# A change to a kernel

A Trainium2 kernel in raw Bass. Each change is traced through the code before it is run; then its result is given, and at the end why.

## The inputs

From the reference program:

~~~python
D_MODEL = 1024
BATCH = 1
SEQ = 256
DEPTH = 2
N_MIXERS = 4
NORM_EPS = 1e-6
Q_BLOCK = 128
ROPE_THETA = 10000.0
FFN_HIDDEN = -(-(8 * D_MODEL // 3) // 256) * 256
HEAD_DIM = 64
NSA_HEADS = D_MODEL // HEAD_DIM
NSA_GROUPS = 4
NSA_CMP_STRIDE = 16
NSA_CMP_LEN = 2 * NSA_CMP_STRIDE
NSA_CMP_HIDDEN = 4 * HEAD_DIM
NSA_SEL_LEN = 64
NSA_N_SEL = 16
NSA_N_LOCAL = 2
NSA_WINDOW = 512
NSA_IN = NSA_HEADS * HEAD_DIM + 6 * NSA_GROUPS * HEAD_DIM + 3 * NSA_HEADS
MLA_HEADS = D_MODEL // 64
MLA_Q_LORA = 3 * D_MODEL // 8
MLA_KV_LORA = D_MODEL // 4
MLA_NOPE = 64
MLA_ROPE = 32
MLA_V = 64
MLA_IN = MLA_Q_LORA + MLA_KV_LORA + MLA_ROPE
RET_HEADS = D_MODEL // 256
RET_QK = 256
RET_V = 2 * RET_QK
RET_CHUNK = 128
RET_IN = 2 * RET_HEADS * RET_QK + 2 * RET_HEADS * RET_V
SSD_INNER = 2 * D_MODEL
SSD_HEADDIM = 64
SSD_HEADS = SSD_INNER // SSD_HEADDIM
SSD_GROUPS = 4
SSD_STATE = 128
SSD_CONV = 4
SSD_CHUNK = 128
SSD_CONV_CH = SSD_INNER + 2 * SSD_GROUPS * SSD_STATE
~~~

The reference program's inputs, by name, type and shape:

~~~text
x: float32 [1, 256, 1024]
c: float32 [1, 1024]
positions: int32 [1, 256]
ada_w: float32 [2, 1024, 6144]
ada_b: float32 [2, 6144]
norm_mix: float32 [2, 1024]
norm_ffn: float32 [2, 1024]
ffn_w_in: float32 [2, 1024, 5632]
ffn_w_out: float32 [2, 2816, 1024]
nsa_w_in: float32 [1, 1024, 2608]
nsa_q_norm: float32 [1, 64]
nsa_k_norm: float32 [1, 3, 64]
nsa_cmp_pe: float32 [1, 2, 32, 64]
nsa_cmp_w1: float32 [1, 2, 2048, 256]
nsa_cmp_w2: float32 [1, 2, 256, 64]
nsa_w_out: float32 [1, 1024, 1024]
mla_w_in: float32 [1, 1024, 672]
mla_q_a_norm: float32 [1, 384]
mla_kv_a_norm: float32 [1, 256]
mla_w_q_b: float32 [1, 384, 1536]
mla_w_kv_b: float32 [1, 256, 2048]
mla_q_norm: float32 [1, 96]
mla_k_norm: float32 [1, 96]
mla_w_out: float32 [1, 1024, 1024]
ret_w_in: float32 [0, 1024, 6144]
ret_gn_w: float32 [0, 2048]
ret_w_out: float32 [0, 2048, 1024]
ssd_w_in: float32 [0, 1024, 5152]
ssd_conv_w: float32 [0, 4, 3072]
ssd_conv_b: float32 [0, 3072]
ssd_dt_bias: float32 [0, 32]
ssd_a_log: float32 [0, 32]
ssd_d: float32 [0, 32]
ssd_norm: float32 [0, 2048]
ssd_w_out: float32 [0, 2048, 1024]
~~~

## The kernel

This version passes the check below. Parts that the changes do not touch are left out, as marked.

~~~python
from contextlib import ExitStack
import numpy as np
import concourse.bass as bass
from concourse import mybir
F32 = mybir.dt.float32
F32R = mybir.dt.float32r
BF16 = mybir.dt.bfloat16
I32 = mybir.dt.int32
ACT = mybir.ActivationFunctionType
ALU = mybir.AluOpType
X = mybir.AxisListType.X
P = 128
S = 256
T = S // P
D = 1024
KD = D // P
# ... lines 17 to 20 left out
H = 16
DH = 64
G = 4
R = H // G
STRIDE = 16
CLEN = 32
NCMP = S // STRIDE - 1
# ... lines 28 to 31 left out
QL, KVL, ROT, NOPE = 384, 256, 32, 64
DQ = NOPE + ROT
QU = R * DQ
MLA_IN = QL + KVL + ROT
FH = 2816
HU = 256
FU = FH // HU
FK = FH // P
NSEG = 12
RING = 4
# ... lines 42 to 52 left out
OUT0 = GATE0 + 2
UP0 = OUT0 + 8
DOWN0 = UP0 + 4 * FU
IN1 = DOWN0 + FK
INB1 = IN1 + 4
KVB1 = INB1 + 2
QB1 = KVB1 + 4
OUT1 = QB1 + 8
UP1 = OUT1 + 8
DOWN1 = UP1 + 4 * FU
END = DOWN1 + FK
NSA_UNITS = {KVC0: 1024, KVS0: 1536, KVW0: 2048, QA0: 0, QB0: 512}
UNIT_EMPTIED = ["act"] * 8 + ["dve"] * (2 + FU + 2) + ["act"] * 10 + ["dve"] * (2 + FU + 2)
U_KVC, U_KVS, U_KVW, U_CMPK, U_QA, U_CMPV, U_QB, U_GATE = range(8)
U_OUT0, U_UP0 = 8, 10
U_DOWN0 = U_UP0 + FU
# ... lines 69 to 71 left out
U_OUT1 = U_QB1 + 4
U_UP1 = U_OUT1 + 2
U_DOWN1 = U_UP1 + FU
# ... lines 75 to 78 left out
T_H0 = _batches(4, "st")
T_KVC = _batches(2, "act")
T_SC = _batches(1, "act")
T_K = _batches(4, "act")
# ... lines 83 to 87 left out
T_HF0 = _batches(4, "st")
T_HID0 = _batches(FU, "st")
T_H1 = _batches(4, "st")
T_CQ = _batches(3, "st")
# ... lines 92 to 95 left out
T_HF1 = _batches(4, "st")
T_HID1 = _batches(FU, "st")
def count_before(owners, n, who):
    return sum(o == who for o in owners[:n])
def stationary_number(batch):
    return count_before(TP_EMPTIED, batch, "st")
def trunk(nc, x_in, c_in, positions, ada_w, ada_b, norm_mix, norm_ffn, ffn_w_in, ffn_w_out,
# ... lines 103 to 106 left out
    with ctx:
        def sb(name, shape, dt, stack=ctx):
            return stack.enter_context(nc.sbuf_tensor(name, shape, dt))
        def sem(name):
            return ctx.enter_context(nc.semaphore(name))
# ... lines 112 to 117 left out
        st_hi = sb("st_hi", [P, KD, S], F32R)
        st_lo = sb("st_lo", [P, KD, S], F32R)
        gate_rows = sb("gate_rows", [P, 2, D], F32)
        scratch = sb("scratch", [P, 2 * D], F32)
        tfull = sb("tfull", [P, 2, 512], F32)
# ... lines 123 to 128 left out
        gain_cols = sb("gain_cols", [P, 4, KD], F32)
        ada_cols = sb("ada_cols", [P, NSEG, KD], F32)
        scale_cols = sb("scale_cols", [P, 4, KD], F32)
# ... lines 132 to 134 left out
        lat_gains = sb("lat_gains", [P, 5], F32)
# ... lines 136 to 142 left out
        stat = sb("stat", [P, 8, 32], F32)
# ... lines 144 to 147 left out
        lin = [ctx.enter_context(nc.psum_tensor(f"lin{n}", [P, 512], F32)) for n in range(4)]
        tp = [ctx.enter_context(nc.psum_tensor(f"tp{n}", [P, 512], F32)) for n in range(2)]
        sc = [ctx.enter_context(nc.psum_tensor(f"sc{n}", [P, 512], F32)) for n in range(2)]
        score = [sc[0], sc[1], lin[2], lin[3]]
        CMP_BANKS = [lin[2], lin[3], lin[0], lin[1]]
# ... lines 153 to 188 left out
            q1_t = sb("q1_t", [P, H, S], F32, mla)
            k1_t = sb("k1_t", [P, H, S], F32, mla)
# ... lines 191 to 203 left out
        landed = [sem(f"landed{n}") for n in range(RING)]
        hi_ready = sem("hi_ready")
        lo_ready = sem("lo_ready")
        slot_used = sem("slot_used")
        unit_empty_act = sem("unit_empty_act")
        unit_empty_dve = sem("unit_empty_dve")
        unit_empty = {"act": unit_empty_act, "dve": unit_empty_dve}
        tp_filled = sem("tp_filled")
# ... lines 212 to 218 stand in the diff
        ada_bias = [sem(f"ada_bias{n}") for n in range(2)]
        ada_used = sem("ada_used")
        acc_zero = sem("acc_zero")
        acc_dve = sem("acc_dve")
        acc_pool = sem("acc_pool")
        ada_red = sem("ada_red")
# ... lines 225 to 230 stand in the diff
        cond_ready = sem("cond_ready")
# ... lines 232 to 236 left out
        resid = sem("resid")
# ... lines 238 to 409 left out
        def _(pool):
            steps = [0]
            def link(ins):
                steps[0] += 1
                ins.then_inc(pool_step, 1)
                pool.wait_ge(pool_step, steps[0])
# ... lines 416 to 448 left out
            for seg in range(2, NSEG):
# ... lines 450 to 454 left out
                for kt in range(KD):
# ... lines 456 to 460 left out
                    add = nc.gpsimd.tensor_tensor(acc, acc, chunk, ALU.add)
# ... lines 462 to 465 left out
            for u in (0, 2):
                pool.wait_ge(q_scaled, u + 1)
                v = q_tok[:, :, QU * u:QU * u + QU].rearrange("p t (h d) -> p t h d", h=R)
                link(rotate(nc.gpsimd, link, scratch[:, 512:1024], v[:, :, :, NOPE:DQ], R, q_factors))
                pool.sem_inc(q_rotated, 1)
        @block.scalar
# ... lines 472 to 477 stand in the diff
                act.wait_ge(act_step, steps[0])
            def high(s, i=None, landed_at=None):
                if s % 2 == 0:
                    b = s // 2
                    act.wait_ge(landed[b % RING], LANDED[b] if landed_at is None else landed_at)
                if s >= RING or i is not None:
                    act.wait_ge(slot_used, at(i, s - RING + 1, 8))
                nc.scalar.activation(part_of(w_hi, s), raw_part(s), ACT.Copy).then_inc(hi_ready, 1)
            def high_to(n):
                while made[0] < n:
                    high(made[0])
# ... lines 489 to 506 stand in the diff
            def attention(n_items, item0, tp0, prob_b, prob_tb):
                for n in range(n_items + 2):
                    if n < n_items:
# ... lines 510 to 512 left out
                        if n >= 3:
                            act.wait_ge(tp_filled, tp0 + n - 2)
                        for t in range(T):
                            w = (t + 1) * P
                            c0 = t * P
                            e = nc.scalar.activation(
                                prob_b[:, n % 3, c0:c0 + w], score[n % 4][:, c0:c0 + w], ACT.Exp,
                                bias=nmax[:, n % 4, t:t + 1],
# ... lines 521 to 527 left out
            def feed_forward(up, down, unit0, tp0):
                def unit(u, i=None):
                    for q in range(4):
                        s = up + 4 * u + 4 + q
                        b = s // 2
                        if q == 2 and (u > 0 or i is not None):
                            batch = tp0 + u - 1
                            act.wait_ge(tp_filled, at(i, batch + 1, 2))
                            nc.scalar.activation(hid_hi[:, bass.ds(at(i, (u - 1) * 512, 1024), 512)],
                                                 tp[batch % 2][:], ACT.Copy).then_inc(st_high, 1)
                        stride = 32
                        if i is not None or s < down:
                            lv = at(i, LANDED[b], stride)
                        else:
                            lv = LANDED[b]
                        high(s, i, lv)
                    act.wait_ge(slot_used, at(i, up + 4 * u + 4, 8))
                    for t in range(T):
                        nc.scalar.activation(silu_a[:, u % 2, t, :], lin[2 * ((unit0 + u) % 2) + t][:, 0:HU],
                                             ACT.Silu).then_inc(silu_ready, 1)
                unit(0)
                with act.Fori(0, (FU - 3) // 2) as i:
                    unit(1, i)
                    unit(2, i)
                unit(FU - 2)
                unit(FU - 1)
# ... lines 554 to 560 stand in the diff
            act.wait_ge(cond_landed, 32)
            nc.scalar.activation(cond[:], cond[:], ACT.Silu).then_inc(cond_ready, 1)
# ... lines 563 to 574 stand in the diff
                for t in range(T):
                    ev = nc.scalar.activation(dst[:, t, c0:c0 + n], lin[2 * (unit % 2) + t][:, 0:n], ACT.Copy)
                ev.then_inc(unit_empty_act, 1)
            def blocks_high(b):
                act.wait_ge(a_full, b + 1)
                nc.scalar.activation(a_hi[:].rearrange("p m c -> p (m c)"), scratch[:], ACT.Copy).then_inc(a_high, 1)
            def compressed_hidden(b, unit, s_end):
                high_to(s_end + 4)
# ... lines 583 to 589 stand in the diff
                act.wait_ge(tp_filled, T_KVC + b + 1)
                nc.scalar.activation(kv_t[:, b, :], tp[(T_KVC + b) % 2][:], ACT.Copy).then_inc(tp_empty_act, 1)
                act.wait_ge(tp_empty_act, b + 1)
                for odd in range(2):
                    src = kv_t[64 * odd:64 * odd + 64, b, :].rearrange("p (j s) -> p j s", j=2)
                    act.dma_start(z[0:64, b, odd::2, :], src).then_inc(z_done, 16)
                    act.dma_start(z[64:128, b, odd::2, 0:S - 1], src[:, :, 1:S]).then_inc(z_done, 16)
# ... lines 597 to 609 left out
            for b in range(2):
                for m in range(2):
                    batch = T_K + 2 * b + m
# ... lines 613 to 619 left out
            for t in range(T):
                act.wait_ge(cmp_maxed, t + 1)
                nc.scalar.activation(tfull[:, t, :], tfull[:, t, :], ACT.Exp).then_inc(cmp_exped, 1)
            for t in range(T):
                act.wait_ge(tp_filled, T_PC + t + 1)
                nc.scalar.activation(probc_t[:, t, :], tp[(T_PC + t) % 2][:], ACT.Copy).then_inc(tp_empty_act, 1)
# ... lines 626 to 639 stand in the diff
                unit_done(s_end)
# ... lines 641 to 645 left out
            act.wait_ge(unit_empty_act, count_before(UNIT_EMPTIED, U_IN1 + 2, "act"))
            for n, (c0, w) in enumerate(((0, QL), (QL, KVL), (QL + KVL, ROT))):
                for t in range(T):
                    at0 = (2 * n + t) * QL if n < 2 else 4 * QL + t * ROT
                    nc.scalar.activation(scratch[:, at0:at0 + w],
# ... lines 651 to 657 stand in the diff
                unit_done(KVB1 + u + 1)
# ... lines 659 to 665 left out
            def heads_copied(batch, j, dst, which):
                act.wait_ge(tp_filled, batch + 1)
                nc.scalar.activation(dst[0:DQ, 2 * j:2 * j + 2, :].rearrange("p h s -> p (h s)"),
                                     tp[batch % 2][0:DQ, :], ACT.Copy,
                                     scale=qk_gain_cols[0:DQ, which:which + 1]).then_inc(tp_empty_act, 1)
            for u in range(4):
                high_to(QB1 + 2 * u + 2 + 4)
                unit_done(QB1 + 2 * u + 2)
                for t in range(T):
                    bank = lin[2 * ((U_QB1 + u) % 2) + t][:, 0:QU]
# ... lines 676 to 686 left out
            act.wait_ge(tp_filled, T_P1)
# ... lines 688 to 697 stand in the diff
            steps = [0]
            made = [0]
            counts = {"scaled": 0, "st": 0, "root": 0, "squares": 0, "resid": 0, "red": 0, "item": 0,
                      "step": 0}
            def link(ins):
                steps[0] += 1
                ins.then_inc(dve_step, 1)
                dve.wait_ge(dve_step, steps[0])
# ... lines 706 to 709 left out
            def low_to(n):
                while made[0] < n:
                    low(made[0])
                    made[0] += 1
            def reciprocal_roots(n, widths):
# ... lines 715 to 725 left out
                for _ in range(3):
                    link(nc.vector.scalar_tensor_tensor(a, y, -0.5, y, ALU.mult, ALU.mult))
# ... lines 728 to 761 stand in the diff
                nc.vector.tensor_tensor(lo, tp[batch % 2][:], hi.bitcast(F32), ALU.subtract).then_inc(st_ready, 1)
            def ada_columns(seg):
                counts["red"] += 1
                dve.wait_ge(ada_red, seg + 1)
                nc.vector.tensor_copy(ada_cols[:, seg, :], sc[seg % 2][:, 0:KD]).then_inc(ada_out, 1)
            def ada_row(seg, row):
                dve.wait_ge(ada_red, seg + 1)
                nc.vector.tensor_copy(gate_rows[:, row, 0:512], sc[0][:])
                nc.vector.tensor_copy(gate_rows[:, row, 512:D], sc[1][:]).then_inc(ada_out, 1)
            def modulation(norm, scale_seg):
# ... lines 772 to 794 stand in the diff
                link(nc.vector.tensor_tensor(squares_buf, src, src, ALU.mult))
                return nc.vector.tensor_reduce(stat[:, 0, n_cols:n_cols + groups], squares_buf, X, ALU.add)
            def attention(n_items, tp0, prob_tb, emit_step, finish_step=lambda k: None,
                          before=lambda n: None):
                for n in range(n_items + R + 3):
                    before(n)
                    if n < n_items:
# ... lines 802 to 804 left out
                        bank = score[n % 4]
# ... lines 806 to 808 left out
                    if 2 <= n < n_items + 2 and TP_EMPTIED[tp0 + n - 2] == "dve":
                        b = tp0 + n - 2
                        dve.wait_ge(tp_filled, b + 1)
                        nc.vector.tensor_copy(prob_tb[:, (n - 2) % 2, 0:3 * P],
                                              tp[b % 2][:, 0:3 * P]).then_inc(tp_empty_dve, 1)
                    if n >= 2 * R and n % R == 0:
# ... lines 815 to 821 stand in the diff
                        s = up + 4 * u + 4 + q
                        if q == 2 and (u > 0 or i is not None):
                            batch = tp0 + u - 1
                            dve.wait_ge(st_high, at(i, st0 + u, 2))
                            cols = bass.ds(at(i, (u - 1) * 512, 1024), 512)
                            nc.vector.tensor_tensor(hid_lo[:, cols], tp[batch % 2][:],
                                                    hid_hi[:, cols].bitcast(F32),
                                                    ALU.subtract).then_inc(st_ready, 1)
                        low(s, i)
                    for t in range(T):
                        dve.wait_ge(silu_ready, at(i, silu0 + T * u + t + 1, 2 * T))
                        ins = nc.vector.tensor_tensor(hid[:, u % 2, t, :], silu_a[:, u % 2, t, :],
                                                      lin[2 * ((unit0 + u) % 2) + t][:, HU:2 * HU], ALU.mult)
                    ins.then_inc(unit_empty_dve, 1)
                silu0 = counts["silu"] if "silu" in counts else 0
                unit(0)
# ... lines 838 to 845 stand in the diff
                made[0] = down + 4
                low_to(down + 5)
                counts["st"] = st0 + FU - 1
                low_from_tp(tp0 + FU - 1, hid_hi[:, (FU - 1) * 512:FU * 512], hid_lo[:, (FU - 1) * 512:FU * 512])
# ... lines 850 to 857 left out
            for bits in (7, 8, 8):
                scale = 2.0 ** (bits - 1 - np.floor(np.log2(left)))
# ... lines 860 to 885 left out
            for a in range(2 * KD):
                seg, kt = divmod(a, KD)
# ... lines 888 to 890 left out
                dve.wait_ge(landed[b % RING], 16 * (b // RING + 1))
                if a > 0:
                    dve.wait_ge(ada_used, a)
                nc.vector.scalar_tensor_tensor(ada_acc[:, seg, :], raw_half(a), cond[:, kt:kt + 1],
                                               ada_acc[:, seg, :], ALU.mult, ALU.add).then_inc(ada_used, 1)
            dve.wait_ge(small_in, N_SMALL)
            link(nc.vector.tensor_scalar(nsa_gains[:, 0:1], nsa_gains[:, 0:1], float(DH ** -0.5), None, ALU.mult))
            normalise_x()
# ... lines 899 to 906 stand in the diff
                    sq = qsq[:, t * 256:(t + 1) * 256].rearrange("p (g d) -> p g d", g=G)
                    link(group_norm(src, t * G, G, DH, sq))
                reciprocal_roots(T * G, [(T * G, DH)])
                for t in range(T):
                    for u in range(2):
                        src = proj[:, t, c0:c0 + G * DH].rearrange("p (g d) -> p g d", g=G)
                        dst = kdup_o[:, b, t * 512:(t + 1) * 512].rearrange("p (g u d) -> p g u d", g=G, u=2)
# ... lines 914 to 939 left out
            def normed_queries(half_of):
# ... lines 941 to 946 left out
                for t in range(T):
                    src = proj[:, t, c0:c0 + D // 2].rearrange("p (h d) -> p h d", d=DH)
# ... lines 949 to 956 left out
            blocks(0)
# ... lines 958 to 963 stand in the diff
            low_to(20)
            blocks_low()
            low_to(24)
# ... lines 967 to 972 stand in the diff
            nc.vector.memset(k_odd[0:64], 0.0)
# ... lines 974 to 988 left out
            dve.wait_ge(tp_filled, T_KC + 1)
            for u in range(2):
                half_p = slice(64 * u, 64 * u + 64)
# ... lines 992 to 999 stand in the diff
                mx = cstat[:, t, :]
# ... lines 1001 to 1060 left out
            def odd_heads(u):
                batch = T_Q1 + 2 * u + 1
                dve.wait_ge(tp_filled, batch + 1)
                nc.vector.tensor_scalar(q1_t[0:DQ, R * u + 2:R * u + 4, :].rearrange("p h s -> p (h s)"),
                                        tp[batch % 2][0:DQ, :], qk_gain_cols[0:DQ, 0:1], None,
                                        ALU.mult).then_inc(tp_empty_dve, 1)
            def output_low(batch0):
                for m in range(4):
# ... lines 1069 to 1098 stand in the diff
            reciprocal_roots(6, [(2, QL), (2, KVL), (2, ROT)])
            for n, (c0, w) in enumerate(((0, QL), (QL, KVL), (QL + KVL, ROT))):
                for t in range(T):
# ... lines 1102 to 1110 stand in the diff
            link(nc.vector.tensor_scalar(qk_gain_cols[:, 0:1], qk_gain_cols[:, 0:1], float(DQ ** -0.5), None,
                                         ALU.mult))
# ... lines 1113 to 1170 left out
            def output_weights(n):
                if n % R == 1 and n < H:
                    low_to(OUT1 + n // R + 1)
# ... lines 1174 to 1190 stand in the diff
            def three(bank, a_h, a_l, w_h, w_l, first, last):
                nc.tensor.matmul(bank, a_h, w_h, start=first, stop=False)
                nc.tensor.matmul(bank, a_h, w_l, start=False, stop=False)
                return nc.tensor.matmul(bank, a_l, w_h, start=False, stop=last)
            def wait_unit(unit, i=None):
# ... lines 1196 to 1198 left out
                pe.wait_ge(unit_empty[who], at(i, count_before(UNIT_EMPTIED, unit - 1, who), 2))
# ... lines 1200 to 1253 left out
            def reduce_columns(seg):
                wait_acc(seg)
                for k in range(KD):
                    ins = nc.tensor.matmul(sc[seg % 2][:, k:k + 1], ada_acc[:, seg % 2, k * P:(k + 1) * P],
                                           ones[:, 0:1], start=True, stop=True)
                ins.then_inc(ada_red, 1)
            def reduce_row(seg):
                wait_acc(seg)
                for n in range(2):
                    ins = nc.tensor.matmul(sc[n][:], ones[:], ada_acc[:, seg % 2, 512 * n:512 * n + 512],
                                           start=True, stop=True)
                ins.then_inc(ada_red, 1)
            def attention(n_items, item0, tp0, step0, q_of, k_of, v_of, prob_b, prob_tb,
                          before=lambda n: None):
                for n in range(n_items + 3):
# ... lines 1269 to 1284 left out
                    if n >= 3:
# ... lines 1286 to 1290 left out
                        bank = lin[step % 2]
# ... lines 1292 to 1295 left out
                        nc.tensor.matmul(bank[:, lo:lo + DH], pt[:, P:2 * P], v_of(i, 0), start=True, stop=False)
                        ins = nc.tensor.matmul(bank[:, lo:lo + DH], pt[:, 2 * P:3 * P], v_of(i, 1),
# ... lines 1298 to 1304 stand in the diff
                    for q in range(4):
                        s = up + 4 * u + q
                        pe.wait_ge(lo_ready, at(i, s + 1, 8))
                        for j in range(2):
                            k = 2 * q + j
                            if j == 0 and u == 0 and i is None:
                                pe.wait_ge(st_ready, st_h + q + 1)
# ... lines 1312 to 1318 left out
                def hidden(u, i=None):
                    batch = tp0 + u
# ... lines 1321 to 1327 left out
                    ins.then_inc(tp_filled, 1)
                one(0)
# ... lines 1330 to 1356 stand in the diff
            transposed_x(T_H0)
# ... lines 1358 to 1367 left out
            for b in range(2):
# ... lines 1369 to 1382 stand in the diff
                                           sc_t[:, (2 * b + k) * P:(2 * b + k + 1) * P], w2[:, b, k, :],
# ... lines 1384 to 1390 left out
            for part in range(2):
                next_tokens()
                for m in range(2 * part, 2 * part + 2):
                    transposes(T_Q + m, [proj[:, t, k * P:(k + 1) * P] for k in (2 * m, 2 * m + 1)
# ... lines 1395 to 1402 stand in the diff
                                 cmp_mask[:, t, :].unsqueeze(1).broadcast_to([P, 2, H // 2 * CP]),
# ... lines 1404 to 1441 left out
                return proj[:, t, c0:c0 + DH]
# ... lines 1443 to 1460 stand in the diff
            transposes(T_CQ, [proj1[:, t, k * P:(k + 1) * P] for k in (3, 4) for t in range(T)])
            transposes(T_CQ + 1, [proj1[:, t, k * P:(k + 1) * P] for k in (0, 1) for t in range(T)])
            transposes(T_CQ + 2, [proj1[:, t, 2 * P:3 * P] for t in range(T)])
            pe.wait_ge(*emptied(T_CQ))
            for u in range(4):
                unit(U_KVB1 + u, KVB1 + u, [[3, 4]], 512, stationary)
            pe.wait_ge(*emptied(T_CQ + 2))
# ... lines 1468 to 1484 left out
            pe.wait_ge(ada_out, 11)
            attention(H, 2 * H, T_P1, 8,
                      lambda n, t: q1_t[:, n, t * P:(t + 1) * P],
                      lambda n, tiles: k1_t[:, n, 0:tiles * P],
                      lambda n, t: v_tok[:, t, n, :], prob1, prob1_t)
# ... lines 1490 to 1497 stand in the diff
        'nsa_w_in', 'nsa_q_norm', 'nsa_k_norm', 'nsa_cmp_pe', 'nsa_cmp_w1', 'nsa_cmp_w2', 'nsa_w_out',
# ... lines 1499 to 1514 left out
~~~

## The check

Each version is built for the chip and then run in the instruction-level simulator with its race detector on. The run must end, and the outputs must be finite and agree with the reference within bounds. A version can fail by a data race, a semaphore race, a deadlock, NaN or inf, wrong values, a read of memory that it has not written, or a refusal by the build. The simulator fills memory that was never written with NaN and refuses most reads of bytes that still belong to an earlier tile.

## Change 1, to the kernel above

~~~diff
--- before.py
+++ after.py
@@ -212,7 +212,6 @@
         tp_empty_act = sem("tp_empty_act")
         tp_empty_dve = sem("tp_empty_dve")
         tp_empty = {"act": tp_empty_act, "dve": tp_empty_dve}
-        t_scaled = sem("t_scaled")
         st_high = sem("st_high")
         st_ready = sem("st_ready")
         ada_landed = [sem(f"ada_landed{n}") for n in range(ARING)]
@@ -225,6 +224,8 @@
         ada_out = sem("ada_out")
         consts = sem("consts")
         inv_ready = sem("inv_ready")
+        half_done = sem("half_done")
+        scales_ready = sem("scales_ready")
         squares = sem("squares")
         xn_ready = sem("xn_ready")
         cond_landed = sem("cond_landed")
@@ -472,6 +473,7 @@
         def _(act):
             steps = [0]
             made = [0]
+            scaled_count = [0]
             def link(ins):
                 steps[0] += 1
                 ins.then_inc(act_step, 1)
@@ -489,18 +491,38 @@
                     made[0] += 1
             def unit_done(s_end):
                 act.wait_ge(slot_used, s_end)
-            def squares_of_x(update):
+            def squares_of_x(k, n):
                 for t in range(T):
-                    if update == 0:
+                    if k == 0:
                         act.wait_ge(x_in_done, 16)
                     else:
-                        act.wait_ge(resid, update)
-                    nc.scalar.activation(scratch[:, t * D:(t + 1) * D], x[:, t, :], ACT.Square,
-                                         accum_out=stat[:, 0, t:t + 1]).then_inc(squares, 1)
-            def high_from_tfull(k0, nk, n_scaled):
-                act.wait_ge(t_scaled, n_scaled + 1)
-                nc.scalar.activation(st_hi[:, k0:k0 + nk, :], tfull[:, n_scaled % 2, 0:nk * S].rearrange(
+                        act.wait_ge(resid, 4 * (k - 1) + 2 * n + t + 1)
+                    nc.scalar.activation(scratch[:, (2 * n + t) * 512:(2 * n + t + 1) * 512],
+                                         x[:, t, 512 * n:512 * n + 512], ACT.Square,
+                                         accum_out=stat[:, 0, 2 * n + t:2 * n + t + 1]).then_inc(squares, 1)
+            def scaled_high(batch, k0, nk, scale, shift=None):
+                m = stationary_number(batch)
+                parity = scaled_count[0] % 2
+                scaled_count[0] += 1
+                act.wait_ge(tp_filled, batch + 1)
+                if m >= 2:
+                    act.wait_ge(st_ready, m - 1)
+                for k in range(nk):
+                    src = tp[batch % 2][:, k * S:(k + 1) * S]
+                    dst = tfull[:, parity, k * S:(k + 1) * S]
+                    if shift is None:
+                        ins = nc.scalar.activation(dst, src, ACT.Copy, scale=scale[:, k:k + 1])
+                    else:
+                        ins = nc.scalar.activation(dst, src, ACT.Identity, scale=scale[:, k:k + 1],
+                                                   bias=shift[:, k:k + 1])
+                link(ins)
+                nc.scalar.activation(st_hi[:, k0:k0 + nk, :], tfull[:, parity, 0:nk * S].rearrange(
                     "p (k s) -> p k s", k=nk), ACT.Copy).then_inc(st_high, 1)
+            def modulated(norm, batch0, shift_seg):
+                act.wait_ge(scales_ready, norm + 1)
+                for m in range(4):
+                    scaled_high(batch0 + m, 2 * m, 2, scale_cols[:, norm, 2 * m:2 * m + 2],
+                                ada_cols[:, shift_seg, 2 * m:2 * m + 2])
             def high_from_tp(batch, dst):
                 act.wait_ge(tp_filled, batch + 1)
                 nc.scalar.activation(dst, tp[batch % 2][:], ACT.Copy).then_inc(st_high, 1)
@@ -554,7 +576,7 @@
                 made[0] = down + 4
                 high_to(down + 5)
                 high_from_tp(tp0 + FU - 1, hid_hi[:, (FU - 1) * 512:FU * 512])
-                high_to(min(down + FK + 4, END))
+                high_to(down + FK)
             with nc.allow_non_contiguous_dma(reason="vectors laid out over partitions"):
                 act.dma_start(cond[:], c_in[0].rearrange("(k p) -> p k", p=P)).then_inc(cond_landed, 16)
                 act.dma_start(pos_i[:], positions[0].rearrange("(t p) -> p t", p=P)).then_inc(cond_landed, 16)
@@ -563,12 +585,13 @@
             with nc.allow_non_contiguous_dma(reason="vectors laid out over partitions"):
                 for dst, src in smalls:
                     act.dma_start(dst, src).then_inc(small_in, 16)
-            squares_of_x(0)
+            squares_of_x(0, 0)
+            squares_of_x(0, 1)
             act.wait_ge(trig_arg, 2)
             nc.scalar.activation(cs[:].rearrange("p a t n -> p (a t n)"),
                                  trig[:, 0:2, :].rearrange("p a n -> p (a n)"), ACT.Sin).then_inc(trig_done, 1)
-            for m in range(4):
-                high_from_tfull(2 * m, 2, m)
+            high_to(4)
+            modulated(0, T_H0, 0)
             def empty_unit(unit, s_end, dst, c0, n):
                 high_to(s_end + 4)
                 unit_done(s_end)
@@ -583,7 +606,11 @@
                 unit_done(s_end)
                 nc.scalar.activation(tfull[:, 0, b * CH:(b + 1) * CH], lin[2 * (unit % 2)][:, 0:CH],
                                      ACT.Silu).then_inc(unit_empty_act, 1)
-            high_to(4)
+            def before_norm(s, k):
+                high_to(s + 2)
+                squares_of_x(k, 0)
+                high_to(s + 4)
+                squares_of_x(k, 1)
             empty_unit(U_KVC, KVC0 + 4, proj, 1024, 512)
             empty_unit(U_KVS, KVS0 + 4, proj, 1536, 512)
             for b in range(2):
@@ -626,14 +653,11 @@
             attention(2 * H, 0, T_P0, prob, prob_t)
             for m in range(4):
                 high_from_tp(T_O0 + m, st_hi[:, 2 * m:2 * m + 2, :].rearrange("p k s -> p (k s)"))
-            high_to(OUT0 + 8 + 4)
-            squares_of_x(4)
-            for m in range(4):
-                high_from_tfull(2 * m, 2, 4 + m)
+            before_norm(OUT0 + 8, 1)
+            modulated(1, T_HF0, 3)
             feed_forward(UP0, DOWN0, U_UP0, T_HID0)
-            squares_of_x(8)
-            for m in range(4):
-                high_from_tfull(2 * m, 2, 8 + m)
+            before_norm(DOWN0 + FK, 2)
+            modulated(2, T_H1, 6)
             for u in range(2):
                 s_end = (INB1, KVB1)[u]
                 high_to(s_end + 4)
@@ -651,7 +675,7 @@
                                          proj1[:, t, c0:c0 + w], ACT.Square,
                                          accum_out=stat[:, 0, 2 * n + t:2 * n + t + 1]).then_inc(squares, 1)
             for m, (k0, nk) in enumerate(((3, 2), (0, 2), (2, 1))):
-                high_from_tfull(k0, nk, 12 + m)
+                scaled_high(T_CQ + m, k0, nk, lat_gains[:, k0:k0 + nk])
             sq_view = scratch[:].rearrange("p (t h d) -> p t h d", t=T, h=H)
             for u in range(4):
                 high_to(KVB1 + u + 1 + 4)
@@ -688,10 +712,8 @@
             attention(H, 2 * H, T_P1, prob1, prob1_t)
             for m in range(4):
                 high_from_tp(T_O1 + m, st_hi[:, 2 * m:2 * m + 2, :].rearrange("p k s -> p (k s)"))
-            high_to(OUT1 + 8 + 4)
-            squares_of_x(12)
-            for m in range(4):
-                high_from_tfull(2 * m, 2, 15 + m)
+            before_norm(OUT1 + 8, 3)
+            modulated(3, T_HF1, 9)
             feed_forward(UP1, DOWN1, U_UP1, T_HID1)
         @block.vector
         def _(dve):
@@ -728,34 +750,27 @@
                     link(nc.vector.tensor_tensor(a, a, v, ALU.mult))
                     link(nc.vector.scalar_tensor_tensor(y, a, 1.5, y, ALU.add, ALU.mult))
             def normalise_x():
-                counts["squares"] += T
+                counts["squares"] += 2 * T
                 dve.wait_ge(squares, counts["squares"])
+                link(nc.vector.tensor_tensor(stat[:, 0, 0:T], stat[:, 0, 0:T], stat[:, 0, T:2 * T], ALU.add))
                 reciprocal_roots(T, [(T, D)])
                 for t in range(T):
                     nc.vector.tensor_scalar(scratch[:, t * D:(t + 1) * D], x[:, t, :], stat[:, 3, t:t + 1],
                                             None, ALU.mult).then_inc(xn_ready, 1)
-            def scale_and_split(batch, k0, nk, scale, shift):
+            def scaled_low(k0, nk):
                 m = counts["scaled"]
                 counts["scaled"] += 1
-                dve.wait_ge(tp_filled, batch + 1)
-                for k in range(nk):
-                    src = tp[batch % 2][:, k * S:(k + 1) * S]
-                    dst = tfull[:, m % 2, k * S:(k + 1) * S]
-                    if shift is None:
-                        ins = nc.vector.tensor_scalar(dst, src, scale[:, k:k + 1], None, ALU.mult)
-                    else:
-                        ins = nc.vector.tensor_scalar(dst, src, scale[:, k:k + 1], shift[:, k:k + 1],
-                                                      ALU.mult, ALU.add)
-                ins.then_inc(t_scaled, 1)
                 counts["st"] += 1
                 dve.wait_ge(st_high, counts["st"])
                 nc.vector.tensor_tensor(
                     st_lo[:, k0:k0 + nk, :], tfull[:, m % 2, 0:nk * S].rearrange("p (k s) -> p k s", k=nk),
                     st_hi[:, k0:k0 + nk, :].bitcast(F32), ALU.subtract).then_inc(st_ready, 1)
-            def modulated(norm, batch0, shift_seg):
+            def modulated(s):
+                low_to(s + 2)
                 for m in range(4):
-                    scale_and_split(batch0 + m, 2 * m, 2, scale_cols[:, norm, 2 * m:2 * m + 2],
-                                    ada_cols[:, shift_seg, 2 * m:2 * m + 2])
+                    scaled_low(2 * m, 2)
+                    if m < 2:
+                        low_to(s + 3 + m)
             def low_from_tp(batch, hi, lo, i=None):
                 counts["st"] += 1
                 dve.wait_ge(st_high, at(i, counts["st"], 2))
@@ -772,23 +787,18 @@
                 dve.wait_ge(ada_out, scale_seg + 1)
                 link(nc.vector.tensor_scalar(scale_cols[:, norm, :], ada_cols[:, scale_seg, :], 1.0, None,
                                              ALU.add))
-                link(nc.vector.tensor_tensor(scale_cols[:, norm, :], scale_cols[:, norm, :],
-                                             gain_cols[:, norm, :], ALU.mult))
-            def update_x(unit, s_end, row, n):
-                dve.wait_ge(slot_used, s_end)
+                nc.vector.tensor_tensor(scale_cols[:, norm, :], scale_cols[:, norm, :],
+                                        gain_cols[:, norm, :], ALU.mult).then_inc(scales_ready, 1)
+            def update_x(unit, row, n):
                 for t in range(T):
-                    bank = lin[2 * (unit % 2) + t]
                     tmp = scratch[:, (2 * n + t) * 512:(2 * n + t + 1) * 512]
-                    xs = x[:, t, 512 * n:512 * n + 512]
-                    ins = nc.vector.tensor_tensor(tmp, bank[:], gate_rows[:, row, 512 * n:512 * n + 512],
-                                                  ALU.mult)
+                    ins = nc.vector.tensor_tensor(tmp, lin[2 * (unit % 2) + t][:],
+                                                  gate_rows[:, row, 512 * n:512 * n + 512], ALU.mult)
                     if t == T - 1:
                         ins.then_inc(unit_empty_dve, 1)
+                        dve.wait_ge(unit_empty_dve, count_before(UNIT_EMPTIED, unit + 1, "dve"))
                     else:
                         link(ins)
-                dve.wait_ge(unit_empty_dve, count_before(UNIT_EMPTIED, unit + 1, "dve"))
-                for t in range(T):
-                    tmp = scratch[:, (2 * n + t) * 512:(2 * n + t + 1) * 512]
                     xs = x[:, t, 512 * n:512 * n + 512]
                     nc.vector.tensor_tensor(xs, xs, tmp, ALU.add).then_inc(resid, 1)
             def group_norm(src, n_cols, groups, width, squares_buf):
@@ -815,7 +825,7 @@
                         emit_step(n // R - 2)
                     if n >= 2 * R + 2 and n % R == 2:
                         finish_step(n // R - 2)
-            def feed_forward(up, down, unit0, tp0, at_end=()):
+            def feed_forward(up, down, unit0, tp0, at_end=lambda: None):
                 st0 = counts["st"]
                 def unit(u, i=None):
                     for q in range(4):
@@ -838,8 +848,7 @@
                 with dve.Fori(0, (FU - 3) // 2) as i:
                     unit(1, i)
                     unit(2, i)
-                for seg in at_end:
-                    ada_columns(seg)
+                at_end()
                 unit(FU - 2)
                 unit(FU - 1)
                 counts["silu"] = silu0 + T * FU
@@ -899,8 +908,7 @@
             ada_columns(0)
             ada_columns(1)
             modulation(0, 1)
-            modulated(0, T_H0, 0)
-            low_to(4)
+            modulated(0)
             def normed_keys(b, c0):
                 for t in range(T):
                     src = proj[:, t, c0:c0 + G * DH].rearrange("p (g d) -> p g d", g=G)
@@ -958,6 +966,7 @@
             blocks_low()
             low_to(16)
             dve.wait_ge(unit_empty_act, 3)
+            ada_row(2, 0)
             normed_keys(1, 2048)
             low_to(18)
             blocks(1)
@@ -967,6 +976,7 @@
             dve.wait_ge(unit_empty_act, 5)
             normed_queries(0)
             low_to(28)
+            ada_columns(3)
             low_to(30)
             dve.wait_ge(unit_empty_act, 7)
             normed_queries(1)
@@ -992,8 +1002,6 @@
                 ins = nc.vector.tensor_scalar(kc_t[half_p, u].rearrange("p g c -> p (g c)"),
                                               tp[T_KC % 2][half_p, 0:P], nsa_gains[half_p, 1:2], None, ALU.mult)
             ins.then_inc(tp_empty_dve, 1)
-            ada_row(2, 0)
-            ada_columns(3)
             for t in range(T):
                 dve.wait_ge(cmp_scored, t + 1)
                 s4 = lin[t][:].rearrange("p (h c) -> p h c", c=CP)
@@ -1069,30 +1077,37 @@
                     low_from_tp(batch0 + m, st_hi[:, 2 * m:2 * m + 2, :].rearrange("p k s -> p (k s)"),
                                 st_lo[:, 2 * m:2 * m + 2, :].rearrange("p k s -> p (k s)"))
             output_low(T_O0)
+            ada_columns(4)
             low_to(OUT0 + 8)
-            update_x(U_OUT0, OUT0 + 4, 0, 0)
-            low_to(OUT0 + 12)
-            update_x(U_OUT0 + 1, OUT0 + 8, 0, 1)
-            ada_columns(4)
+            modulation(1, 4)
+            dve.wait_ge(slot_used, OUT0 + 4)
+            update_x(U_OUT0, 0, 0)
             ada_row(5, 1)
+            low_to(OUT0 + 11)
+            dve.wait_ge(slot_used, OUT0 + 8)
+            update_x(U_OUT0 + 1, 0, 1)
             normalise_x()
-            modulation(1, 4)
-            modulated(1, T_HF0, 3)
-            feed_forward(UP0, DOWN0, U_UP0, T_HID0, (6, 7))
-            low_to(DOWN0 + 20)
+            modulated(UP0)
+            def shift_and_scale():
+                ada_columns(6)
+                ada_columns(7)
+            feed_forward(UP0, DOWN0, U_UP0, T_HID0, shift_and_scale)
+            low_to(DOWN0 + 19)
             ada_row(8, 0)
+            low_to(DOWN0 + FK)
+            modulation(2, 7)
+            dve.wait_ge(half_done, 1)
+            update_x(U_DOWN0, 1, 0)
+            low_to(DOWN0 + FK + 2)
+            dve.wait_ge(slot_used, DOWN0 + FK)
+            update_x(U_DOWN0 + 1, 1, 1)
+            normalise_x()
+            modulated(IN1)
+            nc.vector.memset(q1_t[DQ:P], 0.0)
+            low_to(KVB1)
             ada_columns(9)
-            low_to(DOWN0 + FK + 4)
-            for n in range(2):
-                update_x(U_DOWN0 + n, DOWN0 + FK, 1, n)
-            normalise_x()
-            modulation(2, 7)
-            nc.vector.memset(q1_t[DQ:P], 0.0)
-            modulated(2, T_H1, 6)
-            low_to(IN1 + 4)
+            ada_columns(10)
             nc.vector.memset(k1_t[DQ:P], 0.0)
-            low_to(KVB1)
-            ada_columns(10)
             low_to(KVB1 + 4)
             counts["squares"] += 6
             dve.wait_ge(squares, counts["squares"])
@@ -1102,9 +1117,9 @@
                     src = proj1[:, t, c0:c0 + w]
                     ins = nc.vector.tensor_scalar(src, src, stat[:, 3, 2 * n + t:2 * n + t + 1], None, ALU.mult)
             ins.then_inc(xn_ready, 1)
-            scale_and_split(T_CQ, 3, 2, lat_gains[:, 3:5], None)
-            scale_and_split(T_CQ + 1, 0, 2, lat_gains[:, 0:2], None)
-            scale_and_split(T_CQ + 2, 2, 1, lat_gains[:, 2:3], None)
+            scaled_low(3, 2)
+            scaled_low(0, 2)
+            scaled_low(2, 1)
             sin, cos = cs[:, 0], cs[:, 1]
             hw = ROT // 2
             dve.wait_ge(trig_done, 1)
@@ -1174,17 +1189,21 @@
             attention(H, T_P1, prob1_t, mla_step, before=output_weights)
             output_low(T_O1)
             low_to(OUT1 + 8)
-            update_x(U_OUT1, OUT1 + 4, 0, 0)
-            low_to(OUT1 + 12)
-            update_x(U_OUT1 + 1, OUT1 + 8, 0, 1)
+            modulation(3, 10)
+            dve.wait_ge(slot_used, OUT1 + 4)
+            update_x(U_OUT1, 0, 0)
             ada_row(11, 1)
+            low_to(OUT1 + 11)
+            dve.wait_ge(slot_used, OUT1 + 8)
+            update_x(U_OUT1 + 1, 0, 1)
             normalise_x()
-            modulation(3, 10)
-            modulated(3, T_HF1, 9)
+            modulated(UP1)
             feed_forward(UP1, DOWN1, U_UP1, T_HID1)
             low_to(END)
-            for n in range(2):
-                update_x(U_DOWN1 + n, END, 1, n)
+            dve.wait_ge(half_done, 2)
+            update_x(U_DOWN1, 1, 0)
+            dve.wait_ge(slot_used, END)
+            update_x(U_DOWN1 + 1, 1, 1)
         @block.tensor
         def _(pe):
             xn = [0]
@@ -1298,7 +1317,7 @@
                                                start=False, stop=True)
                         if r == R - 1:
                             ins.then_inc(pv_done, 1)
-            def feed_forward(up, down, unit0, tp0, tp_h, up_reduce=(), down_reduce=lambda: None):
+            def feed_forward(up, down, unit0, tp0, tp_h, up_reduce=lambda: None, down_reduce=lambda: None):
                 st_h, hid0 = stationary_number(tp_h), stationary_number(tp0)
                 def one(u, i=None):
                     wait_unit(unit0 + u, i)
@@ -1330,27 +1349,35 @@
                 with pe.Fori(0, (FU - 3) // 2) as i:
                     one(1, i)
                     one(2, i)
-                for seg in up_reduce:
-                    reduce_columns(seg)
+                up_reduce()
                 one(FU - 2)
                 one(FU - 1)
                 for n in range(2):
                     wait_unit(unit0 + FU + n)
-                for k in range(FK):
-                    s = down + k
-                    pe.wait_ge(lo_ready, s + 1)
-                    pe.wait_ge(st_ready, hid0 + k // 2 + 1)
+                def down_product(k, ns):
                     for t in range(T):
                         c0 = k * S + t * P
-                        for n in range(2):
+                        for n in ns:
+                            s = down + k
                             ins = three(lin[2 * ((unit0 + FU + n) % 2) + t][:], hid_hi[:, c0:c0 + P],
                                         hid_lo[:, c0:c0 + P], w_hi[:, s % RING, 512 * n:512 * n + 512],
                                         w_lo[:, s % RING, 512 * n:512 * n + 512], k == 0, k == FK - 1)
-                    ins.then_inc(slot_used, 1)
+                    return ins
+                for k in range(FK - RING):
+                    pe.wait_ge(lo_ready, down + k + 1)
+                    pe.wait_ge(st_ready, hid0 + k // 2 + 1)
+                    down_product(k, range(2)).then_inc(slot_used, 1)
                     if k == 1:
                         hidden(FU - 1)
-                    if k == 16:
+                    if k == 15:
                         down_reduce()
+                for k in range(FK - RING, FK):
+                    pe.wait_ge(lo_ready, down + k + 1)
+                    pe.wait_ge(st_ready, hid0 + k // 2 + 1)
+                    ins = down_product(k, [0])
+                ins.then_inc(half_done, 1)
+                for k in range(FK - RING, FK):
+                    down_product(k, [1]).then_inc(slot_used, 1)
             pe.wait_ge(consts, 1)
             reduce_columns(0)
             reduce_columns(1)
@@ -1369,14 +1396,17 @@
                 c0 = 1024 + 256 * b
                 transposes(T_KVC + b, [proj[:, t, c0 + P * j:c0 + P * (j + 1)] for j in range(2) for t in range(T)])
             unit(U_KVW, KVW0, FOUR, 512, stationary)
+            reduce_row(2)
             compress(0, U_CMPK, CMPK0)
             unit(U_QA, QA0, FOUR, 512, stationary)
             compress(1, U_CMPV, CMPV0)
+            reduce_columns(3)
             unit(U_QB, QB0, FOUR, 512, stationary)
             pe.wait_ge(unit_empty_act, 6)
             transposes(T_SC, [tfull[:, 0, j * P:(j + 1) * P] for j in range(4)])
             unit(U_GATE, GATE0, [[0, 1, 2, 3], [4, 5, 6, 7]], 48, stationary)
             pe.wait_ge(*emptied(T_SC))
+            pe.wait_ge(ada_out, 4)
             for b in range(2):
                 for k in range(2):
                     ins = nc.tensor.matmul(sc[0][:, b * DH:(b + 1) * DH],
@@ -1395,8 +1425,6 @@
                                          for t in range(T)])
             next_tokens()
             transposes(T_KC, [scratch[:, 2 * DH:4 * DH]])
-            reduce_row(2)
-            reduce_columns(3)
             pe.wait_ge(*emptied(T_KC))
             for t in range(T):
                 nc.tensor.matmul(lin[t][:].rearrange("p (u c) -> p u c", u=2), ident_b[:],
@@ -1443,18 +1471,19 @@
             attention(2 * H, 0, T_P0, 0, nsa_q, nsa_k, nsa_v, prob, prob_t, compressed_values)
             pe.wait_ge(o_steps, 8)
             transposed_o(T_O0, o0)
+            reduce_columns(4)
             unit(U_OUT0, OUT0, FOUR, 512, stationary, st_wait(stationary_number(T_O0)))
+            reduce_row(5)
             unit(U_OUT0 + 1, OUT0 + 4, FOUR, 512, stationary)
-            reduce_columns(4)
-            reduce_row(5)
             transposed_x(T_HF0)
-            def gate_and_shift():
-                reduce_row(8)
-                reduce_columns(9)
-            feed_forward(UP0, DOWN0, U_UP0, T_HID0, T_HF0, (6, 7), gate_and_shift)
+            def shift_and_scale():
+                reduce_columns(6)
+                reduce_columns(7)
+            feed_forward(UP0, DOWN0, U_UP0, T_HID0, T_HF0, shift_and_scale, lambda: reduce_row(8))
             transposed_x(T_H1)
             unit(U_IN1, IN1, FOUR, 512, stationary, st_wait(stationary_number(T_H1)))
             unit(U_IN1 + 1, INB1, [[0, 1, 2, 3], [4, 5, 6, 7]], 160, stationary)
+            reduce_columns(9)
             reduce_columns(10)
             xn[0] += 1
             pe.wait_ge(xn_ready, xn[0])
@@ -1490,8 +1519,8 @@
             pe.wait_ge(pv_empty, 8 + 4)
             transposed_o(T_O1, o1)
             unit(U_OUT1, OUT1, FOUR, 512, stationary, st_wait(stationary_number(T_O1)))
+            reduce_row(11)
             unit(U_OUT1 + 1, OUT1 + 4, FOUR, 512, stationary)
-            reduce_row(11)
             transposed_x(T_HF1)
             feed_forward(UP1, DOWN1, U_UP1, T_HID1, T_HF1)
 _INS = ['x', 'c', 'positions', 'ada_w', 'ada_b', 'norm_mix', 'norm_ffn', 'ffn_w_in', 'ffn_w_out',
~~~

### Trace

**Step 1. Inventory, in diff order.**
- Semaphores: `t_scaled` removed; `half_done`, `scales_ready` added.
- ACT: `squares_of_x(k, n)` now works on 512-column halves of `x`, writing `scratch` and `stat[:,0,0:4]`. `scaled_high` moves the tp→`tfull` scaling from DVE to ACT; `modulated` waits on `scales_ready`.
- ACT: ff tail becomes `high_to(down + FK)`; `high_to(4)` moves earlier; `before_norm` added; T_CQ uses `lat_gains` on ACT.
- DVE: `normalise_x` adds partial sums; `scaled_low`; `modulated(s)` interleaves `low_to`; `modulation` increments `scales_ready`; `update_x` is per t without a slot wait.
- - DVE: segments 2, 3, 4, 5, 8, 9, 11 move, as do the `q1_t`/`k1_t` memsets.
- - PE: down product split, last 4 k by n, `half_done`; reductions 2, 3, 4, 5, 8, 9, 11 move; `wait_ge(ada_out, 4)` before `sc[0]`.

**Step 2. Partial squares.** Does `resid` match? `update_x` increments for n=0 t=0,1, then n=1 t=0,1, so update j reaches 4j+2n+t+1. ACT waits `4 * (k - 1) + 2 * n + t + 1`: k=1 gives 1..4, k=2 gives 5..8, k=3 gives 9..12. Each names the exact add. That add also reads `tmp`, at the same `scratch` columns ACT then overwrites. While ACT writes columns 0..1023, DVE's n=1 update uses 1024..2047; the `x` halves are disjoint too. `squares` grows by 4 per norm and the DVE count by `2 * T`; the T_CQ group keeps 6. The sum is `stat[0:2] + stat[2:4]`, columns 2n+t, so t pairs with t, and it is linked.

**Step 3. Scaling on ACT.** Operands: `Identity` with [P,1] scale and bias, PSUM source, fp32 SBUF output are legal ACTIVATE operands. Is `tfull[:, parity]` free? DVE reads scaled batch i-2 in `scaled_low`. ACT waits `st_ready >= m - 1`, meaning stationary batches 0..m-2 are finished. Within a group i-2 is m-2; across groups it is m-2 or older. Parity: groups of 4, 4, 4, 3, 4, so the last starts at 15, parity 1, on both engines. `link(ins)` orders the scaling before the copy; `st_high` follows it, so DVE's subtract sees both `tfull` and `st_hi`. PE's refill of tp waits on `st_ready`, which follows ACT's read through `st_high`.

**Step 4. Who orders the scale operands for ACT?** `scale_cols`: the multiply carries `scales_ready`, values 1..4. `ada_cols` shifts 0, 3, 6, 9 are copied before `modulation` of 1, 4, 7, 10 in DVE order. `lat_gains` was loaded under `small_in`; DVE waits `N_SMALL` before the first `scales_ready`, so ACT inherits it. Gate row 0 is covered by `modulation(1, 4)`'s wait for 5.

**Step 5. Segment order.** PE: 0,1,2,3,...,11. DVE: 0,1,row 2,3,4,row 5,6,7,row 8,9,10,row 11. They agree. `wait_acc` is left out; the old kernel issued `reduce_row(2)` and `reduce_columns(3)` back to back, both in `sc[1]`, so it must cover `ada_out`; this is an inference.

**Step 6. Early segments 2 and 3, deadlock?** From the offsets, KVW ends at 12, CMPK 16, QA 20, CMPV 24, QB 28, gate 30. DVE's `low_to(16)` needs `slot_used` 12, the end of KVW, after which PE issues `reduce_row(2)`. DVE takes it before `normed_keys(1, ...)`. PE's `reduce_columns(3)` needs three `ada_out`, which row 2 supplies. `low_to(28)` needs 24, the end of CMPV, and PE then reduces 3 before QB. `sc[0]` is rewritten only after `pe.wait_ge(ada_out, 4)`. Gate row 0 now fills earlier; whether `qsq` or another temporary shares `gate_rows` stands in omitted lines. So do the pool's waits ahead of its segment loop.

**Step 7. OUT0.** PE: reduce 4, unit OUT0, reduce 5, unit OUT0+1. `sc[0]` was a score bank, but its exponentials precede the transposes PE has already run. DVE: `ada_columns(4)`, `low_to(OUT0+8)` needing slot 4, update n=0, then row 5, whose reduction needs `ada_out` 5. ACT: `high_to(OUT0+10)` needs slot 6, squares wait resid 1,2 from that update, then `high_to(OUT0+12)`. DVE's `low_to(OUT0+11)` needs `hi_ready` 11, whose ACT chain asks only for finished work and slot 7. No cycle. U_OUT0 uses lin 0,1 and the next unit lin 2,3, so DVE's read and PE's writes are in different banks. The OUT1 sequence has the same form.

**Step 8. Down split.** FK=22, so the first loop is k=0..17 and the second 18..21. Last low, s=DOWN0+21, needs `slot_used` DOWN0+18, posted at k=17. All four slots are then resident, so n=0 for k=18..21 runs without freeing any. `hi` and `lo` stop at `down + FK`, so nothing overwrites a slot PE revisits for n=1; a later high needs `slot_used` first, each increment coming after the slot's n=1 products. Coverage: n=0 and n=1 each get 22 k, with start at k=0 and stop at k=21.

Banks: U_DOWN0=21 gives lin 2,3; unit 22 gives lin 0,1. DVE reads lin 2,3 after `half_done` while PE writes lin 0,1, so no collision. `half_done` sits on the last n=0 matmul, and matmuls complete in order.

**Step 9. Around the split.** `reduce_row(8)` follows k=15. DVE's `low_to(DOWN0+19)` needs slot 15, then row 8 waits for it: satisfiable, since k=15 needs lo 16 and an `st_ready` that DVE has already raised in `feed_forward`. `before_norm(DOWN0+22, 2)`: `high_to(+2)` needs slot DOWN0+20, posted in the n=1 loop; squares wait resid 5,6 after update n=0; DVE then does `low_to(+2)` and waits for slot 22. ACT's `high_to(+4)` needs that same 22. All flow onward. At the end `half_done` 2 and `slot_used` END serve the last updates.

**Step 10. Norm tail and start.** `modulated(s)` on DVE needs hi up to s+4, which ACT made before its own `modulated`. At the start `high_to(4)` precedes `modulated(0, ...)`, so `low_to(2)` does not wait on ACT work that waits on DVE. ff then starts at up+4 on both engines. The last `scaled_low` chain pairs `st_high` with `st_ready` as before.

**Step 11. Segments 9 and 10.** PE reduces them after U_IN1+1; DVE takes them after `low_to(KVB1)`, before `xn_ready`. The pool's last segment needs segment 9 reduced, which comes before any rotation. `wait_ge(ada_out, 11)` before attention still holds. `q1_t` and `k1_t` memsets move later but stay ahead of their use.

**Step 12. Weighing.** No printed line yields a cycle, missing order or wrong index. The riskiest new access is DVE's read of lin 2,3 during PE's n=1 products, closed by `ins.then_inc(half_done, 1)` and the bank parity. What remains is unseen: aliasing of `gate_rows` and the pool's order. Forecast: it should pass.

Verdict before the run: it passes the check (chance of passing: 84 in 100).

### Result

The version passed the check.

## Why change 1 passed

A near version deadlocked:

~~~text
DeadlockException: Deadlock detected!
simulate(): machine quiescent with 34 timeline(s) still parked — deadlock:
  core 0 I-2159: parked on SemWait { wait: SyncWait { sync_type: semaphore, id: 106, ant_name: Some("hi_ready"), wait_mode: sem_ge_imm, wait_value: Some(1), wait_reg: None }, receive_overhead_ns: 7 }
  core 0 I-3641: parked on SemWait { wait: SyncWait { sync_type: semaphore, id: 115, ant_name: Some("st_ready"), wait_mode: sem_ge_imm, wait_value: Some(1), wait_reg: None }, receive_overhead_ns: 29 }
[cut]
~~~

From that version to this one (the hunks that bear on the fault; 15 others are left out):

~~~diff
--- before.py
+++ after.py
@@ -591,4 +591,5 @@
             nc.scalar.activation(cs[:].rearrange("p a t n -> p (a t n)"),
                                  trig[:, 0:2, :].rearrange("p a n -> p (a n)"), ACT.Sin).then_inc(trig_done, 1)
+            high_to(4)
             modulated(0, T_H0, 0)
             def empty_unit(unit, s_end, dst, c0, n):
@@ -611,5 +612,4 @@
                 high_to(s + 4)
                 squares_of_x(k, 1)
-            high_to(4)
             empty_unit(U_KVC, KVC0 + 4, proj, 1024, 512)
             empty_unit(U_KVS, KVS0 + 4, proj, 1536, 512)
~~~

The riskiest point is the start of the first norm, where ACT and DVE now feed each other. ACT's `scaled_high` waits, for stationary batch m of at least 2, on `act.wait_ge(st_ready, m - 1)`. In this norm DVE raises `st_ready` only in `scaled_low`, and its new `modulated(s)` begins with `low_to(s + 2)`, which needs ACT's first weight highs.

In the near version ACT ran `modulated(0, T_H0, 0)` first and reached `high_to(4)` later. Batches 0 and 1 pass; m = 2 cannot pass before `st_ready` 1. ACT waits first for `tp_filled` 3, and PE must refill the bank of batch 0 for it, which by trace step 3 also waits on `st_ready`. DVE is in `low_to(2)`, stopped on `hi_ready` 1. The message prints a wait on `st_ready` 1, I-3641, and one on `hi_ready` 1, I-2159, but names no engine. The second fits DVE's `low_to(2)`. The first is probably PE's refill wait, because ACT's block stands before DVE's in the code and PE's after it; this is an inference, as the lines of `transposes` are left out. ACT would then be parked on `tp_filled`, and the cycle still runs through its unissued highs. Other parked timelines are cut.

Here `high_to(4)` stands before `modulated(0, T_H0, 0)`. Those four highs wait only on landed weights, as s is below `RING`, so DVE gets through `low_to(2)`, `low_to(3)` and `low_to(4)` and raises `st_ready`. The later norms are safe by `before_norm`, which makes highs up to s + 4 before `modulated`.

In the kernel before the change DVE ran `low_to(4)` after its `modulated(0, T_H0, 0)`, so the late `high_to(4)` did no harm.

The rule, in-order waits forming a cycle, comes from the code and the message.

On a chip. No chip run of this version is shown, and a pass in the simulator leaves that open.

The trace in hindsight. Step 10 decided it: "At the start `high_to(4)` precedes `modulated(0, ...)`, so `low_to(2)` does not wait on ACT work that waits on DVE". It is brief and does not spell out m = 2 against `st_ready` 1, and step 12 ranked the down split as riskier. Recounted: scaled groups 4, 4, 4, 3, 4 start the last at 15; `low_to(16)` needs slot 12; `FK` is 22, so the last low needs DOWN0 + 18; unit 21 uses lin 2 and 3. Step 5's `wait_acc` was an inference, and step 11's claim on the pool's last segment rests on left-out lines. In the simulator the pass settles the doubts on `gate_rows` aliasing and the pool's order.

To carry over. When scaling moves to another engine and the partner interleaves weight splitting with it, list each engine's first waits in program order and check that the highs the partner needs are issued before the first wait on the partner's result.
